# Regrouping of the down-projection tiles and their ring counts, with rescheduled norm sums and gate-phase interleaving in a hybrid block kernel

A Trainium2 kernel in raw Bass, reviewed for correctness before it was run.

## The reference

~~~python
import math
import jax, jax.numpy as jnp
from jax import lax
import numpy as np
D_MODEL = 1024
BATCH = 1
SEQ = 2048
DEPTH = 1
CHUNK = 64
PLE_DIM = 256
CONV_DIM = 512
CONV_WIDTH = 31
N_HEADS = 8
N_KV_HEADS = 2
HEAD_DIM = 64
ATTN_DIM = N_HEADS * HEAD_DIM
KV_DIM = N_KV_HEADS * HEAD_DIM
GROUP = N_HEADS // N_KV_HEADS
WINDOW = 128
WINDOW_CHUNKS = WINDOW // CHUNK
ROPE_THETA = 10000.0
D_FF = 2816
FFN_CONV_WIDTH = 3
N_BRANCHES = 2
EPS = 1e-6
IN_DIM = 2 * CONV_DIM + ATTN_DIM + 2 * KV_DIM + N_BRANCHES * D_MODEL
kernel_name = "hybrid_conformer_swa_sink_gated_block"
def rms_norm(x, g):
    xf = x.astype(jnp.float32)
    y = xf * lax.rsqrt(jnp.mean(xf * xf, axis=-1, keepdims=True) + EPS)
    return (y * g.astype(jnp.float32)).astype(x.dtype)
def layer_norm(x, g, b):
    xf = x.astype(jnp.float32)
    mu = jnp.mean(xf, axis=-1, keepdims=True)
    var = jnp.mean(jnp.square(xf - mu), axis=-1, keepdims=True)
    y = (xf - mu) * lax.rsqrt(var + EPS)
    return (y * g.astype(jnp.float32) + b.astype(jnp.float32)).astype(x.dtype)
def causal_depthwise_conv(x, w, b):
    K, C = w.shape
    y = lax.conv_general_dilated(
        x, w[:, None, :].astype(x.dtype), window_strides=(1,), padding=[(K - 1, 0)],
        dimension_numbers=('NWC', 'WIO', 'NWC'), feature_group_count=C)
    return y + b.astype(x.dtype)
def apply_rope(t, positions):
    half = HEAD_DIM // 2
    inv_freq = ROPE_THETA ** (-jnp.arange(half, dtype=jnp.float32) / half)
    ang = positions.astype(jnp.float32)[..., None] * inv_freq
    cos = jnp.cos(ang)[:, :, None, :]
    sin = jnp.sin(ang)[:, :, None, :]
    tf = t.astype(jnp.float32)
    t1, t2 = tf[..., :half], tf[..., half:]
    return jnp.concatenate([t1 * cos - t2 * sin, t2 * cos + t1 * sin], axis=-1).astype(t.dtype)
def sliding_window_sink_attention(q, k, v, sinks):
    B, S = q.shape[0], q.shape[1]
    nc = S // CHUNK
    qc = q.reshape(B, nc, CHUNK, N_KV_HEADS, GROUP, HEAD_DIM)
    kc = k.reshape(B, nc, CHUNK, N_KV_HEADS, HEAD_DIM)
    vc = v.reshape(B, nc, CHUNK, N_KV_HEADS, HEAD_DIM)
    def band(t):
        pad = jnp.zeros_like(t[:, :WINDOW_CHUNKS - 1])
        tp = jnp.concatenate([pad, t], axis=1)
        return jnp.concatenate([tp[:, j:j + nc] for j in range(WINDOW_CHUNKS)], axis=2)
    kb, vb = band(kc), band(vc)
    scale = HEAD_DIM ** -0.5
    scores = jnp.einsum('bnqhgd,bnkhd->bnhgqk', qc, kb,
                        preferred_element_type=jnp.float32) * scale
    key_chunk = (jnp.arange(nc)[:, None] - (WINDOW_CHUNKS - 1)
                 + jnp.arange(WINDOW)[None, :] // CHUNK)
    valid = (key_chunk >= 0)[None, :, None, None, None, :]
    scores = jnp.where(valid, scores, -jnp.inf)
    sink = sinks.astype(jnp.float32).reshape(1, 1, N_KV_HEADS, GROUP, 1, 1)
    m = jnp.maximum(jnp.max(scores, axis=-1, keepdims=True), sink)
    pr = jnp.exp(scores - m)
    denom = jnp.sum(pr, axis=-1, keepdims=True) + jnp.exp(sink - m)
    pr = (pr / denom).astype(v.dtype)
    out = jnp.einsum('bnhgqk,bnkhd->bnqhgd', pr, vb)
    return out.reshape(B, S, ATTN_DIM)
def _normal(k, shape, scale):
    return jax.random.normal(k, shape, jnp.float32) * scale
def setup_inputs(seed: int = 0) -> dict:
    key = jax.random.key(seed)
    ks = jax.random.split(key, 24)
    L, D = DEPTH, D_MODEL
    gain = lambda k, n: 1.0 + _normal(k, (L, n), 0.05)
    return {
        "x": _normal(ks[0], (BATCH, SEQ, D), 1.0),
        "p": _normal(ks[1], (DEPTH, BATCH, SEQ, PLE_DIM), 1.0),
        "positions": (jnp.arange(SEQ, dtype=jnp.int32)[None, :]
                      + jax.random.randint(ks[2], (BATCH, 1), 0, 1024, dtype=jnp.int32)),
        "g_pre_mix": gain(ks[3], D),
        "w_in": _normal(ks[4], (L, D, IN_DIM), D ** -0.5),
        "conv_dw_w": _normal(ks[5], (L, CONV_WIDTH, CONV_DIM), CONV_WIDTH ** -0.5),
        "conv_dw_b": _normal(ks[6], (L, CONV_DIM), 0.02),
        "conv_ln_g": gain(ks[7], CONV_DIM),
        "conv_ln_b": _normal(ks[8], (L, CONV_DIM), 0.02),
        "w_conv_out": _normal(ks[9], (L, CONV_DIM, D), CONV_DIM ** -0.5),
        "attn_sinks": _normal(ks[10], (L, N_HEADS), 1.0),
        "w_attn_out": _normal(ks[11], (L, ATTN_DIM, D), ATTN_DIM ** -0.5),
        "w_out": _normal(ks[12], (L, D, D), D ** -0.5),
        "g_post_mix": gain(ks[13], D),
        "g_pre_ffn": gain(ks[14], D),
        "w_up": _normal(ks[15], (L, D, 2 * D_FF), D ** -0.5),
        "ffn_dw_w": _normal(ks[16], (L, FFN_CONV_WIDTH, D_FF), FFN_CONV_WIDTH ** -0.5),
        "ffn_dw_b": _normal(ks[17], (L, D_FF), 0.02),
        "w_down": _normal(ks[18], (L, D_FF, D), D_FF ** -0.5),
        "g_post_ffn": gain(ks[19], D),
        "w_ple": _normal(ks[20], (L, PLE_DIM, D), PLE_DIM ** -0.5),
        "w_ple_gate": _normal(ks[21], (L, D, D), D ** -0.5),
    }
def reference(x, p, positions, g_pre_mix, w_in, conv_dw_w, conv_dw_b, conv_ln_g, conv_ln_b,
              w_conv_out, attn_sinks, w_attn_out, w_out, g_post_mix, g_pre_ffn, w_up,
              ffn_dw_w, ffn_dw_b, w_down, g_post_ffn, w_ple, w_ple_gate):
    B, S, D = x.shape
    h = x
    split_at = [2 * CONV_DIM, 2 * CONV_DIM + ATTN_DIM, 2 * CONV_DIM + ATTN_DIM + KV_DIM,
                2 * CONV_DIM + ATTN_DIM + 2 * KV_DIM]
    for i in range(DEPTH):
        u = rms_norm(h, g_pre_mix[i])
        z = u @ w_in[i]
        z_glu, q, k, v, z_gate = jnp.split(z, split_at, axis=-1)
        a, b = jnp.split(z_glu, 2, axis=-1)
        c = a * jax.nn.sigmoid(b)
        c = causal_depthwise_conv(c, conv_dw_w[i], conv_dw_b[i])
        c = jax.nn.silu(layer_norm(c, conv_ln_g[i], conv_ln_b[i]))
        y_conv = c @ w_conv_out[i]
        q = apply_rope(q.reshape(B, S, N_HEADS, HEAD_DIM), positions)
        k = apply_rope(k.reshape(B, S, N_KV_HEADS, HEAD_DIM), positions)
        v = v.reshape(B, S, N_KV_HEADS, HEAD_DIM)
        y_attn = sliding_window_sink_attention(q, k, v, attn_sinks[i]) @ w_attn_out[i]
        gates = jax.nn.sigmoid(z_gate).reshape(B, S, N_BRANCHES, D)
        y = gates[:, :, 0, :] * y_conv + gates[:, :, 1, :] * y_attn
        h = h + rms_norm(y @ w_out[i], g_post_mix[i])
        u = rms_norm(h, g_pre_ffn[i])
        gate, val = jnp.split(u @ w_up[i], 2, axis=-1)
        gate = causal_depthwise_conv(gate, ffn_dw_w[i], ffn_dw_b[i])
        f = (jax.nn.gelu(gate, approximate=True) * val) @ w_down[i]
        h = h + rms_norm(f, g_post_ffn[i])
        h = h + (p[i] @ w_ple[i]) * jax.nn.sigmoid(h @ w_ple_gate[i])
    return h
_drawn_inputs = setup_inputs
def setup_inputs(seed=0):
    import zlib
    import numpy as np
    out = dict(_drawn_inputs(seed))
    spreads = {}
    factors = {'conv_ln_b': 3.695, 'attn_sinks': 8.0, 'ffn_dw_b': 5.066}
    for name, (base, spread) in spreads.items():
        noise = np.random.default_rng([zlib.crc32(name.encode()), seed]).standard_normal(out[name].shape)
        drawn = base * np.exp(spread * noise) if base else spread * noise
        out[name] = __import__('jax').numpy.asarray(drawn.astype(out[name].dtype))
    for name, factor in factors.items():
        out[name] = (out[name] * factor).astype(out[name].dtype)
    return out
~~~

## The kernel before

This version passed the check below.

Parts that the change does not touch are left out, as marked.

~~~python
from contextlib import ExitStack
import numpy as np
import concourse.bass as bass
from concourse import mybir
F32 = mybir.dt.float32
F32R = mybir.dt.float32r
I32 = mybir.dt.int32
ALU = mybir.AluOpType
ACT = mybir.ActivationFunctionType
AX = mybir.AxisListType
ds = bass.ds
P = 128
D = 1024
SEQ = 2048
T = 512
CHUNKS = SEQ // T
TT = T // P
KD_ = D // P
CONV = 512
NC = CONV // P
TAPS = 31
HALO = TAPS - 1
HEADS = 8
HD = 64
PAIRS = HEADS // 2
CH = 64
SUB = T // CH
FF = 2816
NF = FF // P
FB = (0, 6, 12, 17, NF)
GROUPS = len(FB) - 1
PLE = 256
NP = PLE // P
EPS = 1e-6
SCALE = HD ** -0.5
SLOTS = 3
H4 = KD_ // 2
PRODUCTS = 7
B_GLU = 0
B_QKV = B_GLU + 2 * NC
B_GA = B_QKV + PAIRS + 2
B_MRG = B_GA + KD_
B_WO = B_MRG + 2 * KD_
B_WP = B_WO + KD_
B_PG = B_WP + NP * KD_ // 8
B_DN = B_PG + KD_
NB = B_DN + GROUPS * KD_
B_UP = NB
UPS = NF * PRODUCTS // 2
GB_BLOCK = [B_MRG + i for i in (0, 1, 3, 5, 8, 9, 12, 13)]
AT_BLOCK = [B_MRG + i for i in (2, 6, 10, 14)]
CV_BLOCK = [B_MRG + i for i in (4, 7, 11, 15)]
MERGE_ORDER = [b for i in range(4) for b in (GB_BLOCK[2 * i], GB_BLOCK[2 * i + 1], AT_BLOCK[i])] + CV_BLOCK
EARLY = 1
EARLY_TILES = 4
# ... lines 56 to 59 left out
def block_order():
    order = [(EARLY, B_WP)]
    for c in range(CHUNKS):
        order += [(c, b) for b in range(B_GLU, B_MRG)]
        order += [(c, b) for b in MERGE_ORDER]
        order += [(c, b) for b in range(B_WO, B_WP)]
    for a in range(0, CHUNKS, 2):
        order += [(a, B_UP + i) for i in range(UPS)]
        order += [(c, B_WP + j // 4) for c, j in projected(a) if j % 4 == 0]
        order += [(a, B_DN + i) for i in range((GROUPS - 1) * KD_)]
        order += [(c, B_DN + (GROUPS - 1) * KD_ + j) for c in (a, a + 1) for j in range(KD_)]
        order += [(c, B_PG + j) for c in (a, a + 1) for j in range(KD_)]
    return order
ORDER = block_order()
PLACE = {cb: n for n, cb in enumerate(ORDER)}
assert len(PLACE) == len(ORDER)
SPLIT = []
KEPT = []
LOADED = []
STORED = []
_loads, _stores = [0] * SLOTS, [0] * SLOTS
_count = 0
for _n, (_c, _b) in enumerate(ORDER):
    _split = _b >= B_WP or _c == 0
    _kept = _b < B_WP and _c == 0
# ... lines 85 to 87 left out
    _loads[_n % SLOTS] += 16 if _split and _b < B_UP else 32
    _stores[_n % SLOTS] += 32 if _kept else 0
    LOADED.append(_loads[_n % SLOTS])
    STORED.append(_stores[_n % SLOTS])
def block_tiles(b):
    if B_DN <= b < B_UP:
        q = (b - B_DN) // KD_
        return FB[q + 1] - FB[q]
    return 8
SUM_PLACE = {1: 3, 2: 0, 4: 2, 5: 1}
RAW_PLACE = {0: 0, 3: 1, 6: 3}
SUM_STEPS = NF * H4
SUM_AT_BLOCK = [n for n, (c, b) in enumerate(ORDER) if 1 <= c and B_QKV <= b < B_WO]
assert len(SUM_AT_BLOCK) > SUM_STEPS
def comb_order(a):
    return (3, 2, 0, 1, 6, 4, 5) if a else (0, 3, 1, 2, 6, 4, 5)
COLS = {}
def _col(name, n):
    COLS[name] = sum(w for _, w in COLS.values()), n
for _name, _n in (("g_pre_mix", KD_), ("conv_w", NC * TAPS), ("conv_b", NC), ("ln_g", NC), ("ln_b", NC),
                  ("g_post_mix", KD_), ("g_pre_ffn", KD_), ("ffn_w", NF * 3), ("ffn_b", NF), ("g_post_ffn", KD_),
                  ("sinks", 2 * PAIRS), ("inv_freq", 1), ("sin_sign", 1), ("half_pi", 1), ("eps", 1)):
    _col(_name, _n)
NCOL = sum(w for _, w in COLS.values())
X, LN, POST, PRE, PF = range(5)
def norm_order():
    order = [(X, 0), (LN, 0)]
    for c in range(CHUNKS):
        if c + 1 < CHUNKS:
            order.append((X, c + 1))
        order += [(POST, c), (PRE, c)]
        if c + 1 < CHUNKS:
            order.append((LN, c + 1))
    return order + [(PF, c) for c in range(CHUNKS)]
SUM_AT = {key: n for n, key in enumerate(norm_order())}
# ... lines 123 to 126 left out
PART_AT = {key: n for n, key in enumerate(key for key in norm_order() if summed_in_parts(key))}
SQ_AT = {}
# ... lines 129 to 133 left out
TWO_PI = 2 * np.pi
# ... lines 135 to 137 left out
MAGIC = 1.5 * 2 ** 23
PI_IN = 3.1415925
def build_kernel(nc, x, p, positions, weights, up_raw, up_quads, columns, identity, split_weights, up_sums, ple_kept, h_kept,
                 u2_kept, diff_kept, f_kept, out):
    with ExitStack() as ctx:
        top = [(nc.sbuf_base + 63) // 64 * 64]
        def region(nbytes):
# ... lines 145 to 147 left out
            return at
        def sb(name, shape, dt, at=None):
            n = 4 * int(np.prod(shape[1:]))
            return nc.alloc_sbuf_tensor_at(name, shape, dt, offset=region(n) if at is None else at)
        K = 1024
# ... lines 153 to 247 left out
        ps = ctx.enter_context(nc.psum_tensor("ps", [P, 8, T], F32))
        BC = 7
        GLU_BANK = (1, 3), (0, 2), (1, 3), (4, 5)
        XS = 5
        EARLY_BANK = 1, 0, 2, XS
        FIRST_ROOT = 4
        FIRST_U = 6, 7
        FIRST_RUN = ((TAPS - 1, 6),), ((TAPS - 1, 7),), ((23, 4), (TAPS - 1, 1)), ((23, 5), (TAPS - 1, 3))
        LATER_RUN = ((10, 6), (TAPS - 1, 4)), ((10, 7), (TAPS - 1, 5)), ((9, 4), (TAPS - 1, 1)), ((9, 5), (TAPS - 1, 3))
        QK_BANK = 0, 2, 1, 3, 4
        V_BANK = 5
        GA_BANK = 2
        SC = 0
        PV = 6
        GB_BANK, CV_BANK, AT_BANK = (0, 2), (1, 3), (4, 5)
        WO_BANK = 0, 2, 6, 7, 1, 3, 4, 5
        UP_BANK = (0, 1, 2), (3, 4, 5)
        WP_BANK = 6, 7, 0, 1
        DN_BANK = 2, 3, 4, 5
        PG_BANK = 0, 1, 2, 6, 3, 4, 5
# ... lines 268 to 279 left out
        def sem(name):
            return ctx.enter_context(nc.semaphore(name))
# ... lines 282 to 289 left out
        def pg_bank(c, j):
            return PG_BANK[(KD_ * (c % 2) + j) % len(PG_BANK)]
        def down_order():
            last = GROUPS - 1
            return [(q, j, s) for q in range(last) for j in range(KD_) for s in range(2)] + [
                (last, j, s) for s in range(2) for j in range(KD_)]
        DIFF_LOADS = 53, 59, 66, 73
        DIFF_UNITS = 15, 17, 19, 21
        DOWN = down_order()
        DOWN_AT = {qjs: m for m, qjs in enumerate(DOWN)}
        COPIED = 2 * KD_
        ADDED = len(DOWN) - COPIED
        def down_block(a, q, j, s):
            return PLACE[a + s if q + 1 == GROUPS else a, B_DN + q * KD_ + j]
        def ring_slot(q, k):
            return ((0, 1, 2, 3, 8, 9), (4, 5, 6, 7, 10, 11))[q % 2][k]
        def comb_source(a, i):
            if i == 5:
                return high_b
            return low_b if a and i == 4 else comb_raw[i]
        def ple_at(c, j):
            if c % 2:
                return ple_b[:, j]
            return ple_a2[:, j - 4] if j in (4, 5) else ple_a[:, j % 6]
        ident_loaded = sem("ident_loaded")
        const_loaded, xh_loaded, pos_loaded, p_loaded = map(sem, ("const_loaded", "xh_loaded", "pos_loaded", "p_loaded"))
        out_stored = [sem(f"out_stored_{s}") for s in range(2)]
        h_stored, u2_stored, f_stored, ple_stored = map(sem, ("h_stored", "u2_stored", "f_stored", "ple_stored"))
        ring_loaded = [sem(f"ring_loaded_{i}") for i in range(12)]
        h_loaded = [sem(f"h_loaded_{i}") for i in range(4)]
        low_b_loaded, high_b_loaded, low_a_loaded, high_a_loaded = map(
# ... lines 321 to 357 left out
        SETUPS = 7
# ... lines 359 to 381 left out
        def _(sp):
# ... lines 383 to 452 left out
            def ple_there(c):
                sp.wait_ge(ple_stored, 16 * sum(len(projected(i)) for i in range(0, c + 1, 2)))
                if c == EARLY:
                    sp.wait_ge(early_stored, 16)
# ... lines 457 to 482 left out
            def up_loads(n, c, b):
                if c == 0 and b - B_UP in DIFF_LOADS:
                    k = DIFF_LOADS.index(b - B_UP)
                    sp.wait_ge(u2_stored, CHUNKS * 16 * KD_)
                    if k == 0:
# ... lines 488 to 492 left out
                if b == B_UP + 35:
                    if c == 0:
                        sp.wait_ge(h_mid, CHUNKS * KD_)
                    else:
                        sp.wait_ge(h3_mid, c * KD_)
                    sp.dma_start(p_feat[:, :, :], p[c]).then_inc(p_loaded, 16)
                if b == B_UP + 61:
                    sp.wait_ge(p_lo, (c + 1) * NP)
                    sp.dma_start(p_feat[:, :, :], p[c + 1]).then_inc(p_loaded, 16)
            def down_loads(n, c, b):
                a = c - c % 2
                at = n - PLACE[a, B_WP]
                for k in ((0, 1, 2), (3, 4), (5,))[at] if 0 <= at < 3 else ():
                    load_f(a, 0, k)
                if B_DN <= b < B_DN + (GROUPS - 1) * KD_:
                    q, j = divmod(b - B_DN, KD_)
                    k = j if q == 0 else j - 3
                    if 0 <= k < FB[q + 2] - FB[q + 1]:
                        load_f(a, q + 1, k)
                    if a == 0 and q == 1 and j < 2:
                        sp.wait_ge(f_stored, 32 * NF)
                        load_diff(low_b, 2, j, low_b_loaded)
                    if a == 0 and (q, j) in ((1, 2), (2, 0)):
                        load_raw(high_b, 3, H4, q - 1, high_b_loaded)
                j = b - B_DN - (GROUPS - 1) * KD_
                if 0 <= j < KD_ and c == a:
                    if 1 <= j < 5:
# ... lines 520 to 525 left out
                        sp.dma_start(tiles, ple_kept[a, :, at:at + 2]).then_inc(x_loaded[j - 5], 16)
            def ple_loads(n, c, b):
                a = c - c % 2
                j = b - B_PG
                if c == a:
                    if 2 <= j < 6:
                        sp.wait_ge(h3_mid, a * KD_ + 2 * (j - 2) + 2)
                        load_h_mix(a + 1, j - 2)
                    if a == 0 and j in (3, 4):
                        load_raw(comb_raw[3], 2, H4, j - 3, high_a_loaded)
                    if a == 0 and j in (5, 6):
                        load_diff(comb_raw[2], 1, j - 5, second_loaded)
                    if j == 6:
                        sp.wait_ge(out_ready, a * KD_ + 2)
                        sp.dma_start(ple_a[:, 0:2], ple_kept[a, :, 6:8]).then_inc(x_loaded[0], 16)
                else:
                    if 1 <= j < 5:
                        sp.wait_ge(h3_mid, (c + 1) * KD_)
                        sp.dma_start(ple_b[:, 2 * j - 2:2 * j], ple_kept[c, :, 2 * j - 2:2 * j]).then_inc(h_loaded[j - 1], 16)
                    if a == 0 and j in (2, 3):
                        load_raw(comb_raw[0], 2, 0, j - 2, low_a_loaded)
                        load_diff(comb_raw[1], 0, j - 2, first_loaded)
                    if a == 0 and j in (4, 5):
                        sp.wait_ge(out_stored[0], 16 * KD_)
                        load_diff(comb_raw[6], 3, j - 4, last_loaded)
# ... lines 551 to 553 left out
            sp.dma_start(p_feat[:, :, :], p[EARLY]).then_inc(early_p, 16)
            for n in range(len(ORDER)):
                c, b = ORDER[n]
                if n >= SLOTS and KEPT[n - (SLOTS - 1)]:
                    store_block(n - (SLOTS - 1))
# ... lines 559 to 609 left out
        def _(act):
# ... lines 611 to 614 left out
            def square(kind, c, j, src, slot):
                q = SQ_AT[kind, c] + j
                act.wait_ge(ss_added, q + 1)
                copy(sq[:, slot], src, ACT.Square).then_inc(sq_ready, 1)
            def sum_round(kind, c):
                act.wait_ge(ss_added, SQ_AT[kind, c] + (NC if kind == LN else KD_) + 2)
                copy(s_hi[:, :], ssum[:, :], ACT.Copy).then_inc(s_hi_ready, 1)
            def mean_round(c):
                act.wait_ge(ln_summed, (c + 1) * (NC - 1))
                copy(s_hi[:, :], ssum[:, :], ACT.Copy).then_inc(mean_hi, 1)
            def root(kind, c, count):
                act.wait_ge(ssum_done, SUM_AT[kind, c] + 1)
                copy(r_row[:, :], ps[:, sum_bank(kind, c)], ACT.Abs_reciprocal_sqrt, bias=column("eps"),
                     scale=1.0 / count).then_inc(row_root, 1)
                act.wait_ge(row_root, SUM_AT[kind, c] + 1)
                copy(sq[:, 0], r_row[:, :], ACT.Square).then_inc(row_square, 1)
            def sum_root(kind, c, count):
                if rounded_with_root((kind, c)):
                    sum_round(kind, c)
# ... lines 634 to 646 left out
            def glu_gate(c, j):
# ... lines 648 to 650 left out
                copy(glu_sg[:, j % 2], ps[:, GLU_BANK[j][1]], ACT.Sigmoid).then_inc(glu_sig, 1)
            def sines(c):
                act.wait_ge(trig_ready, c * 2 + 1)
                copy(cos_t[:, :], trig[:, 1], ACT.Sin, bias=column("half_pi"), scale=-1.0).then_inc(trig_done, 1)
# ... lines 655 to 675 left out
            def attend_exp(c, i):
                for s in range(2):
# ... lines 678 to 681 left out
                    copy(s_sinke[:, s].rearrange("p (g b) -> p g b", g=2),
                         s_sink[:, :].rearrange("p (g s b) -> p g s b", g=2, s=2)[:, :, s], ACT.Exp).then_inc(exp_done, 1)
            def store(c, f):
                act.wait_ge(out_ready, c * KD_ + f + 1)
                act.dma_start(out[c, :, f], result(c)[:, f]).then_inc(out_stored[c % 2], 16)
# ... lines 687 to 750 left out
            def comb_round(a, i):
                if i in (4, 5):
                    wait_before(act, a)
                for k in range(H4):
# ... lines 755 to 760 left out
                    elif a == 0:
                        act.wait_ge(comb_sum, H4 * (1, 2, 6, 4).index(i) + k + 1)
                    elif i == 4:
                        act.wait_ge(low_b_loaded, 64)
                    else:
                        act.wait_ge((first_loaded, second_loaded, last_loaded)[(1, 2, 6).index(i)], 32)
                    copy(comb_hi[i][:, k], comb_source(a, i)[:, k], ACT.Copy).then_inc(comb_rounded, 1)
            def keep_first(a, t):
# ... lines 769 to 869 left out
            def keep_ple(a, m):
                c, j = projected(a)[m]
                act.wait_ge(ple_out, sum(len(projected(i)) for i in range(0, a, 2)) + m + 1)
                act.dma_start(ple_kept[c, :, j], result(c)[:, j]).then_inc(ple_stored, 16)
            def projection(a):
# ... lines 875 to 883 left out
            def dn_done(a, q, j, s):
                if q + 1 < GROUPS and s == 0:
                    act.wait_ge(dn_tile, a // 2 * (GROUPS - 1) * KD_ + q * KD_ + j + 1)
                else:
                    act.wait_ge(block_done, down_block(a, q, j, s) + 1)
            def down_copies(a):
                act.wait_ge(ple_stored, 16 * sum(len(projected(i)) for i in range(0, a + 2, 2)))
                for j in range(KD_):
                    for s in range(2):
                        dn_done(a, 0, j, s)
                        copy(result(a + s)[:, j], ps[:, DN_BANK[DOWN_AT[0, j, s] % 4]], ACT.Copy).then_inc(dn_first, 1)
            def down_square(c, j):
                a = c - c % 2
                act.wait_ge(dn_acc, a // 2 * ADDED + DOWN_AT[GROUPS - 1, j, c % 2] - COPIED + 1)
                square(PF, c, j, result(c)[:, j], j % 2)
            def h3_tile(c, j):
                act.wait_ge(h3_mid, c * KD_ + j + 1)
                copy(u_hi[:, j] if c % 2 == 0 else y_hi[:, j], result(c)[:, j], ACT.Copy).then_inc(h3_hi, 1)
            def ple_gate(c, j):
                done(c, B_PG + max(j, 3))
                copy(ps[:, pg_bank(c, j)], ps[:, pg_bank(c, j)], ACT.Sigmoid).then_inc(ple_sig, 1)
            def gate_phase(a):
                b = a + 1
                down_copies(a)
                for j in range(KD_):
                    down_square(a, j)
                sum_root(PF, a, D)
                for j in range(KD_):
                    h3_tile(a, j)
                    down_square(b, j)
                sum_root(PF, b, D)
                for j in range(4):
                    h3_tile(b, j)
                for j in range(4):
                    ple_gate(a, j)
                    if j:
                        store(a, j - 1)
                for j in range(4, KD_):
                    h3_tile(b, j)
                for j in range(4, KD_):
                    ple_gate(a, j)
                    store(a, j - 1)
                store(a, KD_ - 1)
                more = b + 1 < CHUNKS
                if more:
                    comb_round(b + 1, 3)
                    comb_round(b + 1, 2)
                for j in range(4):
                    ple_gate(b, j)
                    if j:
                        store(b, j - 1)
                for j in range(4, KD_):
                    if more and j < 7:
                        comb_round(b + 1, (0, 1, 6)[j - 4])
                    ple_gate(b, j)
                    if j + 1 < KD_ or not more:
                        store(b, j - 1)
                if not more:
                    store(b, KD_ - 1)
            warm_root()
            for k in range(TT):
# ... lines 945 to 947 left out
            act.wait_ge(const_loaded, 16)
            sum_root(X, 0, D)
            u_tile(0, 0)
            for f in range(1, KD_):
                u_tile(0, f)
                if f <= EARLY_TILES:
                    early_evict(f - 1)
            act.wait_ge(early_out, EARLY_TILES)
            act.dma_start(ple_kept[EARLY, :, 0:EARLY_TILES], h[:, KD_ - EARLY_TILES:]).then_inc(early_stored, 16)
            for c in range(CHUNKS):
                more = c + 1 < CHUNKS
                if c == 0:
                    for j in range(NC):
                        glu_gate(0, j)
                    sines(0)
                else:
                    sum_round(POST, c - 1)
                    glu_gate(c, 0)
                    root(POST, c - 1, D)
                    for j in range(5):
                        mid_square(c - 1, j)
                    sines(c)
                    glu_gate(c, 1)
                    for j in range(5, KD_):
                        mid_square(c - 1, j)
                    sum_root(PRE, c - 1, D)
                    glu_gate(c, 2)
                    for j in range(KD_):
                        keep_u2(c - 1, j)
                    glu_gate(c, 3)
                for j in range(PAIRS + 1):
                    rope_swap(c, j)
                value_out(c)
                attend_exp(c, 0)
                value_rows(c)
                for i in range(SUB // 2):
                    attend(c, i)
                gate_b_tile(c, 0)
                gate_b_tile(c, 1)
                if c == 0:
                    mean_round(c)
                    centred_squares(c, 0, NC)
                    gate_b_tile(c, 2)
                    sum_round(LN, c)
                    gate_b_tile(c, 3)
                    sum_root(LN, c, CONV)
                    silu(c, 0, NC)
                    gate_b_tile(c, 4)
# ... lines 996 to 1000 left out
                    x_squares(1, 4, KD_)
                    sum_round(X, 1)
                    merge_y(c, 0)
                    merge_y(c, 1)
                    sum_root(X, 1, D)
                    merge_y(c, 2)
                    merge_y(c, 3)
# ... lines 1008 to 1040 left out
        def _(pe):
# ... lines 1042 to 1059 left out
            def by_remainder(bank, c, b, kk, hi, stop):
                return nc.tensor.matmul(bank, w_lo[:, PLACE[c, b] % SLOTS, kk], hi, start=False, stop=stop)
            def full_block(c, b, bank, hi, lo, between=None, at=4):
                if SPLIT[PLACE[c, b]]:
                    rounded_there(c, b)
# ... lines 1065 to 1078 left out
                last.then_inc(block_done, 1)
            def by_tile(c, b, banks, hi, lo, hi_there, lo_there, count, between=None):
                n = len(banks)
                if SPLIT[PLACE[c, b]]:
# ... lines 1083 to 1118 left out
            def warm_up(n):
                for _ in range(n):
                    nc.tensor.matmul(ps[:, GLU_BANK[1][0]], ones[:, :], v_even[:, 0:TT].rearrange("p t n -> p (t n)"), start=True, stop=True)
            def token_sums(kind, c):
                bank = ps[:, sum_bank(kind, c)]
                if summed_in_parts((kind, c)):
# ... lines 1125 to 1129 left out
                else:
                    pe.wait_ge(ss_added, SQ_AT[kind, c] + (NC if kind == LN else KD_) + 2)
                    nc.tensor.matmul(bank, ones[:, :], ssum[:, :], start=True, stop=True).then_inc(ssum_done, 1)
            def glu_pair(c, j, between=None):
                if j == 2:
                    pe.wait_ge(glu_done, c * NC + 1)
# ... lines 1136 to 1161 left out
            def attend(c, i):
# ... lines 1163 to 1176 left out
                for s in range(2):
# ... lines 1178 to 1184 left out
                    last.then_inc(pv_done, 1)
            def gate_b_block(c, j, between=None, at=4):
                if j >= 2:
                    pe.wait_ge(gate_b_ready, c * KD_ + j - 1)
                elif j == 1:
                    pe.wait_ge(gate_a_ready, c * KD_ + KD_ - 1)
                full_block(c, GB_BLOCK[j], GB_BANK[j % 2], u_hi, u_lo, between=between, at=at)
            def attention_outs(c, i, between=None):
                b = AT_BLOCK[i]
                first = SPLIT[PLACE[c, b]]
# ... lines 1195 to 1267 left out
            def combined(a, t, i):
                if t == 0:
                    pe.wait_ge(comb_rest, (a // 2 * PRODUCTS + comb_order(a).index(i) + 1) * H4)
            def up_unit(a, t, between=None):
                unit = a // 2 * NF + t
                gate_low, gate_high, value = UP_BANK[t % 2]
# ... lines 1274 to 1318 left out
            def projection(a):
                before = sum(len(projected(i)) for i in range(0, a, 2))
                pe.wait_ge(p_lo, (a + 2) * NP)
                pe.wait_ge(ft_ready, (a // 2 + 1) * NF - 1)
                for m in range(0, len(projected(a)), 4):
                    c, first = projected(a)[m]
                    b = B_WP + first // 4
# ... lines 1326 to 1342 left out
                    pe.wait_ge(dn_acc, a // 2 * ADDED + m - 3 - COPIED)
            def down_tile(a, q, j, s):
                m = DOWN_AT[q, j, s]
                down_free(a, m)
                many = FB[q + 1] - FB[q]
                c = a + s if q + 1 == GROUPS else a
                b = B_DN + q * KD_ + j
                bank = ps[:, DN_BANK[m % 4]]
                rounded_there(c, b)
                for k in range(many):
                    slot = ring_slot(q, k)
                    if j == 0:
                        uses = (GROUPS * (a // 2) + q) // 2 + 1
                        if k == 5:
                            uses = a // 2 + 1
                        pe.wait_ge(ring_loaded[slot], 32 * uses)
                    by_rounded(bank, c, b, k, ring_hi[slot][:, s], ring_lo[slot][:, s], k == 0)
                ready(c, b)
                for k in range(many):
                    last = by_remainder(bank, c, b, k, ring_hi[ring_slot(q, k)][:, s], k == many - 1)
                last.then_inc(block_done if s or q + 1 == GROUPS else dn_tile, 1)
            def ple_gates(c, after=None):
                a = c - c % 2
                hi, lo = (y_hi, y_lo) if c % 2 else (u_hi, u_lo)
                if c % 2:
                    pe.wait_ge(out_ready, a * KD_ + 5)
                else:
                    pe.wait_ge(dn_acc, (a // 2 + 1) * ADDED - 3)
                    pe.wait_ge(ple_out, sum(len(projected(i)) for i in range(0, a + 2, 2)))
                by_tile(c, B_PG, [pg_bank(c, j) for j in range(4)], hi, lo, h3_hi, h3_lo, c * KD_)
                if after is not None:
                    after()
                for j in range(4, KD_):
                    n = KD_ * (c % 2) + j
                    if n < len(PG_BANK):
                        pe.wait_ge(dn_acc, (a // 2 + 1) * ADDED)
                    else:
                        pe.wait_ge(out_ready, a * KD_ + n - len(PG_BANK) + 1)
                    full_block(c, B_PG + j, pg_bank(c, j), hi, lo)
            warm_up(3)
            for k in range(TT):
                pe.wait_ge(x_pair, k + 1)
                sums = nc.tensor.matmul(ps[:, XS], ones[:, :], h[:, k], start=k == 0, stop=k == TT - 1)
            sums.then_inc(ssum_done, 1)
            early_tiles()
            for c in range(CHUNKS):
                more = c + 1 < CHUNKS
                if c == 0:
                    for j in range(NC):
                        pe.wait_ge(early_out, (1, 3, 3, 4)[j])
                        glu_pair(0, j)
                else:
                    pe.wait_ge(y2_out, (c - 1) * KD_ + 6)
                    glu_pair(c, 0)
                    token_sums(POST, c - 1)
                    glu_pair(c, 1)
                    glu_pair(c, 2)
                    token_sums(PRE, c - 1)
                    pe.wait_ge(y2_out, c * KD_)
                    glu_pair(c, 3)
                queries_keys(c)
                scores(c, 0)
                for i in range(SUB // 2):
                    attend(c, i)
                if c == 0:
                    for i in range(KD_ // 2):
                        gate_b_block(c, 2 * i, between=(lambda: conv_mean(0)) if i == 1 else None)
                        gate_b_block(c, 2 * i + 1)
                        attention_outs(c, i, between=(lambda: token_sums(LN, 0)) if i == 1 else None)
                    for i in range(KD_ // 2):
                        if i == 2:
                            token_sums(X, 1)
                        conv_outs(c, i)
                else:
                    for i in range(KD_ // 2):
                        gate_b_block(c, 2 * i, between=(lambda: token_sums(LN, c)) if i == 3 else None, at=2)
                        gate_b_block(c, 2 * i + 1, between=(lambda: conv_mean(c)) if i == 2 else None)
                        attention_outs(c, i)
                    for i in range(KD_ // 2):
                        conv_outs(c, i)
                pe.wait_ge(gate_b_ready, c * KD_ + KD_)
                if c == 0:
                    pe.wait_ge(row_step, 2 * SUM_AT[X, 1] + 1)
                by_tile(c, B_WO, WO_BANK[0:4], y_hi, y_lo, y_hi_ready, y_lo_ready, c * KD_)
                if c and more:
                    token_sums(X, c + 1)
                for j in range(4, KD_):
                    if c and more and WO_BANK[j] == XS:
                        pe.wait_ge(row_step, 2 * SUM_AT[X, c + 1] + 1)
                    full_block(c, B_WO + j, WO_BANK[j], y_hi, y_lo)
            for a in range(0, CHUNKS, 2):
                for t in range(NF):
                    sums = {0: POST, 7: PRE}.get(t) if a == 0 else None
                    up_unit(a, t, between=None if sums is None else lambda: token_sums(sums, CHUNKS - 1))
                projection(a)
                for q, j, s in DOWN:
                    if (q, j, s) == (GROUPS - 1, 2, 1):
                        token_sums(PF, a)
                    down_tile(a, q, j, s)
                ple_gates(a, after=lambda: token_sums(PF, a + 1))
                ple_gates(a + 1)
        @block.vector
        def _(dve):
            V = nc.vector
            dve.sem_inc(ss_added, 2)
# ... lines 1448 to 1606 left out
            def score_maxima(c, i):
# ... lines 1608 to 1616 left out
                V.tensor_tensor(s_sink[:, :], column_range("sinks"), s_m[:, :], ALU.subtract)
                V.tensor_scalar(s_neg[:, :], s_m[:, :], -1.0, None, ALU.mult).then_inc(sm_ready, 1)
            def attend(c, i):
                more = i + 1 < SUB // 2
# ... lines 1621 to 1725 left out
            def comb_rests(a, i):
                for k in range(H4):
                    dve.wait_ge(comb_rounded, (a // 2 * PRODUCTS + comb_order(a).index(i)) * H4 + k + 1)
                    V.tensor_tensor(comb_lo[i][:, k], comb_source(a, i)[:, k], comb_hi[i][:, k].bitcast(F32),
                                    ALU.subtract).then_inc(comb_rest, 1)
# ... lines 1731 to 1818 left out
            def add_down(a, q, j, s):
                m = DOWN_AT[q, j, s]
                if q + 1 < GROUPS and s == 0:
                    dve.wait_ge(dn_tile, a // 2 * (GROUPS - 1) * KD_ + q * KD_ + j + 1)
                else:
                    dve.wait_ge(block_done, down_block(a, q, j, s) + 1)
# ... lines 1825 to 1829 left out
                V.tensor_tensor(tile, tile, ps[:, DN_BANK[m % 4]], ALU.add).then_inc(dn_acc, 1)
            def h3_tile(c, j):
                if j >= 2:
                    dve.wait_ge(h3_mid, c * KD_ + j - 1)
# ... lines 1834 to 1836 left out
                V.tensor_tensor(result(c)[:, j], h_mix[:, j], h_tmp[:, j % 2], ALU.add).then_inc(h3_mid, 1)
            def h3_rest(c, j):
                hi, lo = (y_hi, y_lo) if c % 2 else (u_hi, u_lo)
                dve.wait_ge(h3_hi, c * KD_ + j + 1)
                V.tensor_tensor(lo[:, j], result(c)[:, j], hi[:, j].bitcast(F32), ALU.subtract).then_inc(h3_lo, 1)
            def ple_add(c, j):
                item = c * KD_ + j + 1
                g = c // 2
# ... lines 1845 to 1856 left out
            def down_phase(a):
                b, last = a + 1, GROUPS - 1
                for q in range(1, last):
                    for j in range(KD_):
# ... lines 1861 to 1873 left out
                for j in range(KD_):
                    if j + 2 < KD_:
                        add_down(a, last, j + 2, 1)
                    h3_tile(a, j)
                    if j:
                        add_square(PF, b, j - 1)
                        h3_rest(a, j - 1)
                h3_rest(a, KD_ - 1)
                add_square(PF, b, KD_ - 1)
            def gate_phase(a):
                b = a + 1
                more = b + 1 < CHUNKS
                token_norm(PF, b, D)
                for j in range(4):
                    h3_tile(b, j)
                    if j:
                        h3_rest(b, j - 1)
                h3_rest(b, 3)
                for j in range(4):
                    ple_add(a, j)
                for j in range(4, KD_):
                    h3_tile(b, j)
                    if j > 4:
                        h3_rest(b, j - 1)
                h3_rest(b, KD_ - 1)
                for j in range(4, KD_):
                    ple_add(a, j)
                if more:
                    comb_rests(b + 1, 3)
                    comb_rests(b + 1, 2)
                for j in range(4):
                    ple_add(b, j)
                for j in range(4, KD_):
                    if more and j < 7:
                        comb_rests(b + 1, (0, 1, 6)[j - 4])
                    ple_add(b, j)
                if more:
                    comb_rests(b + 1, 4)
# ... lines 1912 to 1920 left out
            for c in range(CHUNKS):
# ... lines 1922 to 1944 left out
                else:
# ... lines 1946 to 1949 left out
                    glu_halo(c)
                    dve.wait_ge(bc_ready, SUM_AT[POST, c - 1] + 1)
                    dve.wait_ge(xh_loaded, c * 16 * TT)
                    for j in range(KD_ + 1):
# ... lines 1954 to 2051 left out
            for a in range(0, CHUNKS, 2):
                up_phase(a)
                down_phase(a)
                gate_phase(a)
            dve.wait_ge(row_root, len(SUM_AT))
def _tiles(w, rows, cols):
    return [w[r * P:(r + 1) * P, n * P:(n + 1) * P] for r, n in zip(rows, cols)]
# ... lines 2059 to 2061 left out
def weight_stream(w_in, w_conv_out, w_attn_out, w_out, w_down, w_ple, w_ple_gate):
    tiles = []
    w_attn_out = across_groups(w_attn_out, 0)
    def column_of(w, n, rows=None):
        tiles.extend(_tiles(w, rows or range(w.shape[0] // P), [n] * (len(rows) if rows else w.shape[0] // P)))
    def by_tile(w, columns):
# ... lines 2068 to 2111 left out
def column_array(g_pre_mix, conv_dw_w, conv_dw_b, conv_ln_g, conv_ln_b, g_post_mix, g_pre_ffn, ffn_dw_w, ffn_dw_b,
# ... lines 2113 to 2120 left out
    parts = {
# ... lines 2122 to 2125 left out
        "inv_freq": np.tile(inv_freq, P // half)[:, None], "sin_sign": sign[:, None],
# ... lines 2127 to 2132 left out
def kernel(x, p, positions, g_pre_mix, w_in, conv_dw_w, conv_dw_b, conv_ln_g, conv_ln_b, w_conv_out, attn_sinks,
# ... lines 2134 to 2151 left out
    args = {k: nc.dram_tensor(f"in_{k}", a.shape, mybir.dt.from_np(a.dtype), kind="ExternalInput").ap()
            for k, a in arrays.items()}
    split_weights = nc.dram_tensor("split_weights", (B_WP, 2, P, 8 * P), F32, kind="Internal").ap()
    up_sums = nc.dram_tensor("up_sums", (NF, 4, P, H4 * P), F32, kind="Internal").ap()
    ple_kept = nc.dram_tensor("ple_kept", (CHUNKS, P, KD_, T), F32, kind="Internal").ap()
    h_kept = nc.dram_tensor("h_kept", (CHUNKS, P, KD_, T), F32, kind="Internal").ap()
    u2_kept = nc.dram_tensor("u2_kept", (CHUNKS, P, KD_, T), F32, kind="Internal").ap()
    diff_kept = nc.dram_tensor("diff_kept", (H4, P, 4 * T), F32, kind="Internal").ap()
    f_kept = nc.dram_tensor("f_kept", (NF, 2, P, 2 * T), F32, kind="Internal").ap()
    out = nc.dram_tensor("out_h", (CHUNKS, P, KD_, T), F32, kind="ExternalOutput").ap()
# ... lines 2162 to 2166 left out
~~~

## The change

The change shortens several stalls between phases. The first down-projection group shrinks to four feed-forward tiles (`FB = (0, 4, 10, 16, NF)`), so that fewer reloads stand before it, and a helper `ring_uses` counts how often each ring slot has been filled. The weight sums of the up projection begin earlier, and the POST norm's token sums move inside a matmul block. In the final gate phase, the PLE gate and output work of the even chunk is interleaved with the `h3` tiles of the odd chunk on the Scalar and Vector engines.

~~~diff
--- before.py
+++ after.py
@@ -26,9 +26,9 @@
 CH = 64
 SUB = T // CH
 FF = 2816
 NF = FF // P
-FB = (0, 6, 12, 17, NF)
+FB = (0, 4, 10, 16, NF)
 GROUPS = len(FB) - 1
 PLE = 256
 NP = PLE // P
 EPS = 1e-6
@@ -96,9 +96,9 @@
     return 8
 SUM_PLACE = {1: 3, 2: 0, 4: 2, 5: 1}
 RAW_PLACE = {0: 0, 3: 1, 6: 3}
 SUM_STEPS = NF * H4
-SUM_AT_BLOCK = [n for n, (c, b) in enumerate(ORDER) if 1 <= c and B_QKV <= b < B_WO]
+SUM_AT_BLOCK = [n for n, (c, b) in enumerate(ORDER) if 1 <= c and B_GLU + 4 <= b < B_WO]
 assert len(SUM_AT_BLOCK) > SUM_STEPS
 def comb_order(a):
     return (3, 2, 0, 1, 6, 4, 5) if a else (0, 3, 1, 2, 6, 4, 5)
 COLS = {}
@@ -302,8 +302,11 @@
         def down_block(a, q, j, s):
             return PLACE[a + s if q + 1 == GROUPS else a, B_DN + q * KD_ + j]
         def ring_slot(q, k):
             return ((0, 1, 2, 3, 8, 9), (4, 5, 6, 7, 10, 11))[q % 2][k]
+        def ring_uses(a, q, k):
+            held = [g for g in range(q % 2, GROUPS, 2) if k < FB[g + 1] - FB[g]]
+            return a // 2 * len(held) + held.index(q) + 1
         def comb_source(a, i):
             if i == 5:
                 return high_b
             return low_b if a and i == 4 else comb_raw[i]
@@ -501,9 +504,9 @@
                     sp.dma_start(p_feat[:, :, :], p[c + 1]).then_inc(p_loaded, 16)
             def down_loads(n, c, b):
                 a = c - c % 2
                 at = n - PLACE[a, B_WP]
-                for k in ((0, 1, 2), (3, 4), (5,))[at] if 0 <= at < 3 else ():
+                for k in ((0, 1), (2,), (3,))[at] if 0 <= at < 3 else ():
                     load_f(a, 0, k)
                 if B_DN <= b < B_DN + (GROUPS - 1) * KD_:
                     q, j = divmod(b - B_DN, KD_)
                     k = j if q == 0 else j - 3
@@ -534,9 +537,9 @@
                     if a == 0 and j in (3, 4):
                         load_raw(comb_raw[3], 2, H4, j - 3, high_a_loaded)
                     if a == 0 and j in (5, 6):
                         load_diff(comb_raw[2], 1, j - 5, second_loaded)
-                    if j == 6:
+                    if j == 7:
                         sp.wait_ge(out_ready, a * KD_ + 2)
                         sp.dma_start(ple_a[:, 0:2], ple_kept[a, :, 6:8]).then_inc(x_loaded[0], 16)
                 else:
                     if 1 <= j < 5:
@@ -912,19 +915,25 @@
                     h3_tile(a, j)
                     down_square(b, j)
                 sum_root(PF, b, D)
                 for j in range(4):
+                    ple_gate(a, j)
+                for j in range(3):
                     h3_tile(b, j)
-                for j in range(4):
+                    store(a, j)
+                ple_gate(a, 4)
+                h3_tile(b, 3)
+                store(a, 3)
+                ple_gate(a, 5)
+                h3_tile(b, 4)
+                store(a, 4)
+                h3_tile(b, 5)
+                store(a, 5)
+                h3_tile(b, 6)
+                h3_tile(b, 7)
+                for j in (6, 7):
                     ple_gate(a, j)
-                    if j:
-                        store(a, j - 1)
-                for j in range(4, KD_):
-                    h3_tile(b, j)
-                for j in range(4, KD_):
-                    ple_gate(a, j)
-                    store(a, j - 1)
-                store(a, KD_ - 1)
+                    store(a, j)
                 more = b + 1 < CHUNKS
                 if more:
                     comb_round(b + 1, 3)
                     comb_round(b + 1, 2)
@@ -960,19 +969,18 @@
                     for j in range(NC):
                         glu_gate(0, j)
                     sines(0)
                 else:
-                    sum_round(POST, c - 1)
+                    sum_root(POST, c - 1, D)
                     glu_gate(c, 0)
-                    root(POST, c - 1, D)
                     for j in range(5):
                         mid_square(c - 1, j)
-                    sines(c)
                     glu_gate(c, 1)
                     for j in range(5, KD_):
                         mid_square(c - 1, j)
                     sum_root(PRE, c - 1, D)
                     glu_gate(c, 2)
+                    sines(c)
                     for j in range(KD_):
                         keep_u2(c - 1, j)
                     glu_gate(c, 3)
                 for j in range(PAIRS + 1):
@@ -1351,12 +1359,9 @@
                 rounded_there(c, b)
                 for k in range(many):
                     slot = ring_slot(q, k)
                     if j == 0:
-                        uses = (GROUPS * (a // 2) + q) // 2 + 1
-                        if k == 5:
-                            uses = a // 2 + 1
-                        pe.wait_ge(ring_loaded[slot], 32 * uses)
+                        pe.wait_ge(ring_loaded[slot], 32 * ring_uses(a, q, k))
                     by_rounded(bank, c, b, k, ring_hi[slot][:, s], ring_lo[slot][:, s], k == 0)
                 ready(c, b)
                 for k in range(many):
                     last = by_remainder(bank, c, b, k, ring_hi[ring_slot(q, k)][:, s], k == many - 1)
@@ -1392,10 +1397,9 @@
                         pe.wait_ge(early_out, (1, 3, 3, 4)[j])
                         glu_pair(0, j)
                 else:
                     pe.wait_ge(y2_out, (c - 1) * KD_ + 6)
-                    glu_pair(c, 0)
-                    token_sums(POST, c - 1)
+                    glu_pair(c, 0, between=lambda: token_sums(POST, c - 1))
                     glu_pair(c, 1)
                     glu_pair(c, 2)
                     token_sums(PRE, c - 1)
                     pe.wait_ge(y2_out, c * KD_)
@@ -1431,9 +1435,9 @@
                         pe.wait_ge(row_step, 2 * SUM_AT[X, c + 1] + 1)
                     full_block(c, B_WO + j, WO_BANK[j], y_hi, y_lo)
             for a in range(0, CHUNKS, 2):
                 for t in range(NF):
-                    sums = {0: POST, 7: PRE}.get(t) if a == 0 else None
+                    sums = {1: POST, 7: PRE}.get(t) if a == 0 else None
                     up_unit(a, t, between=None if sums is None else lambda: token_sums(sums, CHUNKS - 1))
                 projection(a)
                 for q, j, s in DOWN:
                     if (q, j, s) == (GROUPS - 1, 2, 1):
@@ -1883,21 +1887,18 @@
             def gate_phase(a):
                 b = a + 1
                 more = b + 1 < CHUNKS
                 token_norm(PF, b, D)
-                for j in range(4):
+                ple_add(a, 0)
+                ple_add(a, 1)
+                for j in range(KD_):
                     h3_tile(b, j)
                     if j:
                         h3_rest(b, j - 1)
-                h3_rest(b, 3)
-                for j in range(4):
-                    ple_add(a, j)
-                for j in range(4, KD_):
-                    h3_tile(b, j)
-                    if j > 4:
-                        h3_rest(b, j - 1)
+                    if j in (0, 1, 2, 4):
+                        ple_add(a, (2, 3, 4, None, 5)[j])
                 h3_rest(b, KD_ - 1)
-                for j in range(4, KD_):
+                for j in (6, 7):
                     ple_add(a, j)
                 if more:
                     comb_rests(b + 1, 3)
                     comb_rests(b + 1, 2)
~~~

## The check

The check is the build for the chip, then a run in the instruction-level simulator with its race detector on. The run must end, and the outputs must be finite and agree with the reference within bounds. The ways it can end:

A. it passes
B. a data race: two accesses to the same memory (SBUF, PSUM or DRAM) that nothing orders, a PSUM bank conflict among them
C. a semaphore race: a wait that different increments can meet, or an increment or clear that is not ordered with a wait and can change what the wait sees
D. deadlock or hang: instructions wait on each other for ever, whether the build finds the cycle, the simulator stops, or the run times out
E. NaN or inf turns up in an output or on the way
F. wrong values: finite, but they differ from the reference by more than the check allows
G. a read of memory that was never written or still holds another tile's data, or an access out of bounds
H. the build refuses the kernel: no space, an operand or instruction that the hardware rules do not allow, or a check of the builder such as low-precision accumulation
I. the chip stops the program with an error

## The review, before the run

**Group sizes against ring loads (least trusted).** `FB` gives sizes 4, 6, 6, 6, where it gave 6, 6, 5, 5. Each feed-forward tile must be brought into its ring slot by one `load_f`, and the tensor queue waits for it with `pe.wait_ge(ring_loaded[slot], 32 * ring_uses(a, q, k))`.

The visible calls of `load_f`, trip by trip:
- Group 0 is loaded by `((0, 1), (2,), (3,))[at]`, which gives k = 0..3. Four of four are loaded.
- Group 1 is loaded during q = 0 with `k = j`. Here j runs 0..7 and the guard is k < 6, so k = 0..5. Six of six are loaded.
- Group 2 is loaded during q = 1 with `k = j - 3`. Since j ends at `KD_ - 1` = 7, k ends at 4. The guard `0 <= k < FB[q + 2] - FB[q + 1]` would admit k = 5, but that needs j = 8. Five of six are loaded.
- Group 3 is loaded during q = 2 with the same formula. Five of six are loaded.

Under the old sizes, groups 2 and 3 had five tiles and `j - 3` fitted exactly. The diff leaves this formula alone.

**What the wait then sees.** For a = 0, q = 2, k = 5, `ring_slot` gives slot 9. `held` is [2], because group 0 has only four tiles, so `ring_uses` returns 1 and the wait asks for 32. Group 0 used to fill slot 9 with its k = 5 and no longer does, so `ring_loaded[9]` stays at 0.

The tensor queue therefore stops in `down_tile(0, 2, 0, 0)` before the k = 5 matmul. `dn_tile` and `block_done` stop rising, so `add_down` on the Vector engine waits for ever. The weight stream cannot refill its three slots and stops a few blocks later.

An unseen loader is unlikely. The old group-0 code passed k = 0..5 to `load_f` one at a time, and the old count for k = 5 (`a // 2 + 1`) matched exactly one load per pair. If the run got past this point, group 3 would lack tile 21 in the same way. Slot 11 would hold one fill from group 1 while the wait asks for 64.

**`ring_uses` itself.** It is right for a complete set of loads. Slots 0–3 count groups 0 and 2, slots 8–9 count group 2 only, and slots 4–7, 10 and 11 count groups 1 and 3.

**Gate phase.** No cycle was found:
- ACT runs `ple_gate(a, 0..3)` after `sum_root(PF, b, D)`, and the first four PE banks are finished before those sums.
- DVE runs `ple_add(a, 0)` and `ple_add(a, 1)` and then `h3_tile(b, 0)`, which frees ACT's first `h3_tile`.
- `ple_add(a, 4)` follows `h3_tile(b, 2)`, and ACT's `ple_gate(a, 4)` needs nothing later than that.
- `ple_add(a, 5)` follows `h3_tile(b, 4)` and `h3_rest(b, 3)`, and ACT rounds tile 3 before `ple_gate(a, 5)`.
- `ple_sig` and `out_ready` still rise in tile order 0..7, so the counted waits keep their meaning.

**PLE reload at j = 7.** It still waits for `out_ready` at `a * KD_ + 2`, so `ple_a[:, 0:2]` is free. Its consumers are tiles 6 and 7, which come later. This is safe.

**PSUM gate banks.** The waits `a * KD_ + 5` and `n - len(PG_BANK) + 1` still cover the earlier user of each bank. This is safe.

**Weight-sum steps.** 34 × 3 = 102 places exceed 88 steps, so the assert holds. The staging memory at the earlier GLU blocks is not shown, which leaves a small race risk.

**POST sums.** `sum_root(POST, c - 1, D)` now stands before `glu_gate(c, 0)`. It relies on `rounded_with_root` covering POST and on DVE not needing `glu_sig` first, neither of which is shown. The move from unit 0 to unit 1 likewise rests on unseen ACT order. Either of these would also end in a hang.

**Numerics.** Regrouping alters only the order of the additions, so values are not at risk.

Chances: A 4%, B 6%, C 1%, D 85%, E 1%, F 1%, G 1%, H 1%, I 0%.

Forecast: D

## The result

The version deadlocked.

~~~text
DeadlockException: Deadlock detected!
simulate(): machine quiescent with 33 timeline(s) still parked — deadlock:
  core 0 I-1672: parked on SemWait { wait: SyncWait { sync_type: semaphore, id: 148, ant_name: Some("block_done"), wait_mode: sem_ge_imm, wait_value: Some(282), wait_reg: None }, receive_overhead_ns: 0 }
  core 0 I-16863: parked on DeviceAcquire { device: Engine { engine: PE, component: WAIT_STAGE }, role: OTHER, parts: DeviceParts { mask: 65535, mode: 0 } }
  core 0 I-16863: parked on SemWait { wait: SyncWait { sync_type: semaphore, id: 120, ant_name: Some("ring_loaded_9"), wait_mode: sem_ge_imm, wait_value: Some(32), wait_reg: None }, receive_overhead_ns: 29 }
  core 0 I-16864: parked on DeviceAcquire { device: Engine { engine: PE, component: WAIT_STAGE }, role: OTHER, parts: DeviceParts { mask: 65535, mode: 0 } }
  core 0 I-16866: parked on DeviceAcquire { device: Engine { engine: PE, component: WAIT_STAGE }, role: OTHER, parts: DeviceParts { mask: 65535, mode: 0 } }
  core 0 I-16867: parked on DeviceAcquire { device: Engine { engine: PE, component: WAIT_STAGE }, role: OTHER, parts: DeviceParts { mask: 65535, mode: 0 } }
  core 0 I-16868: parked on DeviceAcquire { device: Engine { engine: PE, component: WAIT_STAGE }, role: OTHER, parts: DeviceParts { mask: 65535, mode: 0 } }
  core 0 I-16869: parked on DeviceAcquire { device: Engine { engine: PE, component: WAIT_STAGE }, role: OTHER, parts: DeviceParts { mask: 65535, mode: 0 } }
  core 0 I-16870: parked on DeviceAcquire { device: Engine { engine: PE, component: WAIT_STAGE }, role: OTHER, parts: DeviceParts { mask: 65535, mode: 0 } }
  core 0 I-16871: parked on DeviceAcquire { device: Engine { engine: PE, component: WAIT_STAGE }, role: OTHER, parts: DeviceParts { mask: 65535, mode: 0 } }
  core 0 I-25849: parked on SemWait { wait: SyncWait { sync_type: semaphore, id: 226, ant_name: Some("dn_tile"), wait_mode: sem_ge_imm, wait_value: Some(17), wait_reg: None }, receive_overhead_ns: 11 }
  core 0 I-3982: parked on SemWait { wait: SyncWait { sync_type: semaphore, id: 143, ant_name: Some("w_loaded_2"), wait_mode: sem_ge_imm, wait_value: Some(2672), wait_reg: None }, receive_overhead_ns: 35 }
  core 0 I-3984: parked on DeviceAcquire { device: Engine { engine: Pool, component: WAIT_STAGE }, role: OTHER, parts: DeviceParts { mask: 65535, mode: 0 } }
  core 0 I-3985: parked on DeviceAcquire { device: Engine { engine: Pool, component: WAIT_STAGE }, role: OTHER, parts: DeviceParts { mask: 65535, mode: 0 } }
[cut]
~~~

## The repair

A later version passed the same check. Against the failing version:

~~~diff
--- before.py
+++ after.py
@@ -503,19 +503,19 @@
                     sp.wait_ge(p_lo, (c + 1) * NP)
                     sp.dma_start(p_feat[:, :, :], p[c + 1]).then_inc(p_loaded, 16)
             def down_loads(n, c, b):
                 a = c - c % 2
                 at = n - PLACE[a, B_WP]
                 for k in ((0, 1), (2,), (3,))[at] if 0 <= at < 3 else ():
                     load_f(a, 0, k)
                 if B_DN <= b < B_DN + (GROUPS - 1) * KD_:
                     q, j = divmod(b - B_DN, KD_)
-                    k = j if q == 0 else j - 3
+                    k = j if q == 0 else j - 2
                     if 0 <= k < FB[q + 2] - FB[q + 1]:
                         load_f(a, q + 1, k)
                     if a == 0 and q == 1 and j < 2:
                         sp.wait_ge(f_stored, 32 * NF)
                         load_diff(low_b, 2, j, low_b_loaded)
                     if a == 0 and (q, j) in ((1, 2), (2, 0)):
                         load_raw(high_b, 3, H4, q - 1, high_b_loaded)
                 j = b - B_DN - (GROUPS - 1) * KD_
                 if 0 <= j < KD_ and c == a:
~~~

## Why

**The cause.** `FB = (0, 4, 10, 16, NF)` gives down groups of 4, 6, 6 and 6 feed-forward tiles. `down_loads` still issues the tiles of groups 2 and 3 with `k = j if q == 0 else j - 3`. The loop index `j` ends at 7, so `k` ends at 4. The guard `if 0 <= k < FB[q + 2] - FB[q + 1]:` would admit `k = 5`, which would need `j = 8`. The last tile of group 2 (tile 15) and of group 3 (tile 21) is therefore never loaded. Under the old sizes 6, 6, 5, 5 the offset of 3 fitted exactly.

**The waiter.** In `down_tile(0, 2, 0, 0)` the tensor queue waits slot by slot. For `k = 5`, `ring_slot` gives slot 9. In `ring_uses`, `held` is `[2]`, because group 0 now has only four tiles, so the wait asks for 32. The tool shows PE parked on `ring_loaded_9` with `wait_value: Some(32)`. The `dn_tile` wait for 17 fixes the place: 2 × 8 + 0 + 1 = 17, which is `add_down(0, 2, 0, 0)`.

**The holder.** There is none, so this is a missing increment and not two engines waiting on each other. Counting `ORDER`:
- There are 1 + 4 × 46 + 77 = 262 blocks before the projection.
- The projection adds three blocks: two for each chunk of the pair, less `(EARLY, B_WP)`, which already stands first in `ORDER`. So the down blocks begin at 265.
- Group 2's loads belong to blocks 276 to 280. Group 2's first weight block is 281.

**What follows from it.** `block_done` at 282 means that block 281 is finished, and it cannot finish. `w_loaded_2` at 2672 is the count that the printed rules give for block 284, the next user of the weight slot of block 281. So the weight stream has gone past every block that issues group 2's loads and has stopped three blocks after 281. No printed line later in its queue would raise `ring_loaded_9` either: only even groups with `k = 5` use slot 9, and the second pair has the same limit. The `dn_tile`, `block_done` and `w_loaded_2` waits are consequences.

**The repair.** It is one line: `k = j if q == 0 else j - 2`. Now `j` = 2 to 7 gives `k` = 0 to 5, and both late groups get all six loads. This is a cure. The missing tile is brought in, the wait stands as it was, and the version passed the check, outputs included.

The new offset also looks like the smallest safe one. The tool's wait for block 281 before block 284 suggests that loading block n follows the end of block n − 3. At `j = 2` that is the last block of the group that used the ring slot before.

**What had no part.** `ring_uses` is correct. The old rule `a // 2 + 1` would have asked slot 9 for 32 as well. `SUM_AT_BLOCK`, the moved POST sums, the `j == 7` reload and the gate-phase order all remain unchanged in the passing version.

**Not settled.** The body of `load_f` is left out, so what else orders the reuse of a ring slot is not visible. The engine of I-1672 is not printed. That it is the load queue is inferred from the counts.

## On a chip

The fault would hang a chip too: no printed line raises `ring_loaded[9]`, so the tensor queue would wait for ever and the execute would time out. This rests on the code, and on the Trainium skill's "Debugging Trainium Hangs", which lists unsatisfiable semaphore waits as a cause of hangs; no chip run is shown.

## The review in hindsight

The review named the fault, the place and the letter. The deciding step was to count loads against tiles for each group with the new sizes. It wrote: "Since j ends at `KD_ - 1` = 7, k ends at 4", and set that against a guard that admits 5. It then computed the wait itself, 32 on slot 9 in `down_tile(0, 2, 0, 0)`, and both numbers stand in the tool's message. It also foresaw that the weight stream would stop a few blocks later.

Its use of the old code to rule out a hidden loader was sound: the old group-0 list passed k = 0 to 5 one at a time, and the old count for `k == 5` matched one load per pair.

The lesser doubts it left open were the earlier weight-sum blocks, `sum_root(POST, c - 1, D)` before `glu_gate(c, 0)`, and the move to unit 1. The later version keeps all of these lines and passed, so none of them was a fault under this check.

## What to carry to other kernels

When a change resizes groups or tiles, recount every loop that issues loads on a shifted index such as `j - 3`: its largest value must reach the last tile of the largest group that the loop loads. A guard like `k < size` only limits such a loop from above and does not show that it gets that far. For each slot, put the number of fills that are issued beside the number the consumer waits for. Here the new consumer count was right and the producer one short.
